# A change to a kernel

A Trainium2 kernel in Tile. Each change is traced through the code before it is run; then its result is given, and at the end why.

## The inputs

From the reference program:

~~~python
D_MODEL = 1024
BATCH = 1
SEQ = 256
DEPTH = 1
D_RNN = 1024
RNN_BLOCKS = 16
RNN_BW = D_RNN // RNN_BLOCKS
CONV_W = 4
LRU_C = 8.0
N_HEADS = 16
N_KV = 4
HEAD_DIM = 64
GROUP = N_HEADS // N_KV
WINDOW = 128
BLOCK_Q = 128
Q_DIM = N_HEADS * HEAD_DIM
KV_DIM = N_KV * HEAD_DIM
N_EXPERTS = 32
TOP_K = 4
D_FF = 1024
SWIGLU_LIMIT = 7.0
SWIGLU_ALPHA = 1.702
MOE_BLOCK = 128
EPS = 1e-6
SPLITS = (D_RNN, D_RNN, Q_DIM, KV_DIM, KV_DIM, D_MODEL, D_MODEL)
D_IN = sum(SPLITS)
kernel_name = "hybrid_rglru_swa_sink_moe_block"
_drawn_inputs = setup_inputs
def setup_inputs(seed: int = 0) -> dict:
    key = jax.random.key(seed)
    ks = jax.random.split(key, 24)
    f32 = jnp.float32
    L = DEPTH
    def nrm(k, shape, scale):
        return jax.random.normal(k, shape, f32) * scale
    def gain(k, shape):
        return 1.0 + 0.05 * jax.random.normal(k, shape, f32)
    u = jax.random.uniform(ks[12], (L, D_RNN), f32, 0.9, 0.999)
    sig = u ** (1.0 / LRU_C)
    rg_lambda = jnp.log(sig) - jnp.log1p(-sig)
    return {
        "x": nrm(ks[0], (BATCH, SEQ, D_MODEL), 1.0),
        "c": nrm(ks[1], (BATCH, D_MODEL), 1.0),
        "w_ada": nrm(ks[2], (L, D_MODEL, 6 * D_MODEL), 0.5 * D_MODEL ** -0.5),
        "b_ada": nrm(ks[3], (L, 6 * D_MODEL), 0.02),
        "norm_pre_mix": gain(ks[4], (L, D_MODEL)),
        "norm_post_mix": gain(ks[5], (L, D_MODEL)),
        "norm_pre_ffn": gain(ks[6], (L, D_MODEL)),
        "norm_post_ffn": gain(ks[7], (L, D_MODEL)),
        "w_in": nrm(ks[8], (L, D_MODEL, D_IN), D_MODEL ** -0.5),
        "b_in": nrm(ks[9], (L, D_IN), 0.02),
        "conv_w": nrm(ks[10], (L, CONV_W, D_RNN), CONV_W ** -0.5),
        "conv_b": nrm(ks[11], (L, D_RNN), 0.02),
        "rg_w_a": nrm(ks[13], (L, RNN_BLOCKS, RNN_BW, RNN_BW), RNN_BW ** -0.5),
        "rg_b_a": nrm(ks[14], (L, D_RNN), 0.02),
        "rg_w_x": nrm(ks[15], (L, RNN_BLOCKS, RNN_BW, RNN_BW), RNN_BW ** -0.5),
        "rg_b_x": nrm(ks[16], (L, D_RNN), 0.02),
        "rg_lambda": rg_lambda,
        "attn_sinks": nrm(ks[17], (L, N_HEADS), 0.5),
        "w_o_rnn": nrm(ks[18], (L, D_RNN, D_MODEL), D_RNN ** -0.5),
        "w_o_attn": nrm(ks[19], (L, Q_DIM, D_MODEL), Q_DIM ** -0.5),
        "w_out": nrm(ks[20], (L, D_MODEL, D_MODEL), D_MODEL ** -0.5),
        "router_w": nrm(ks[21], (L, D_MODEL, N_EXPERTS), D_MODEL ** -0.5),
        "router_b": nrm(ks[22], (L, N_EXPERTS), 0.01),
        "moe_w1": nrm(jax.random.fold_in(ks[23], 0), (L, N_EXPERTS, D_MODEL, 2 * D_FF), D_MODEL ** -0.5),
        "moe_b1": nrm(jax.random.fold_in(ks[23], 1), (L, N_EXPERTS, 2 * D_FF), 0.02),
        "moe_w2": nrm(jax.random.fold_in(ks[23], 2), (L, N_EXPERTS, D_FF, D_MODEL), D_FF ** -0.5),
        "moe_b2": nrm(jax.random.fold_in(ks[23], 3), (L, N_EXPERTS, D_MODEL), 0.02),
    }
def setup_inputs(seed=0):
    import zlib
    import numpy as np
    out = dict(_drawn_inputs(seed))
    spreads = {}
    factors = {'norm_post_ffn': 4.123,
     'rg_b_a': 8.0,
     'rg_b_x': 8.0,
     'attn_sinks': 4.331,
     'router_b': 3.359,
     'moe_b1': 8.0,
     'moe_b2': 8.0}
    for name, (base, spread) in spreads.items():
        noise = np.random.default_rng([zlib.crc32(name.encode()), seed]).standard_normal(out[name].shape)
        drawn = base * np.exp(spread * noise) if base else spread * noise
        out[name] = __import__('jax').numpy.asarray(drawn.astype(out[name].dtype))
    for name, factor in factors.items():
        out[name] = (out[name] * factor).astype(out[name].dtype)
    return out
~~~

## The kernel

This version passes the check below.

~~~python
import math
from contextlib import ExitStack
import concourse.bass as bass
import concourse.tile as tile
from concourse import mybir
from concourse._compat import with_exitstack
F32 = mybir.dt.float32
I32 = mybir.dt.int32
AF = mybir.ActivationFunctionType
OP = mybir.AluOpType
AX = mybir.AxisListType
ENG = mybir.EngineType
P = 128
D = 1024
S = 256
KC = D // P
NH = 16
E = 32
CAP = 64
NR = S // CAP
EPS = 1e-6
LIMIT = 7.0
ALPHA = 1.702
RING = 15
AGAIN = 6
NEG = -1.0e30
BIG = 3.0e38
VEC = {}
_o = 0
for _n, _w in (("b_ada", 48), ("n_pre_mix", 8), ("n_post_mix", 8), ("n_pre_ffn", 8), ("n_post_ffn", 8),
               ("b_xr", 8), ("b_gr", 8), ("b_q", 8), ("b_k", 2), ("b_ga_r", 8), ("b_ga_a", 8),
               ("cw0", 8), ("cw1", 8), ("cw2", 8), ("cw3", 8), ("cb", 8), ("rba", 8), ("rbx", 8), ("lam", 8)):
    VEC[_n] = (_o, _w)
    _o += _w
NVEC = _o
ROWS = {"v": (0, 256), "sink": (256, 16), "rb": (272, 32)}
NROW = 304
@with_exitstack
def tile_hybrid_block(ctx: ExitStack, tc: tile.TileContext, x_in, xT, c, vecs, rows, w_ada, w_g1, w_qk, w_v, w_gate,
                      w_bd, w_or, w_oa, w_o, w_router, w1, b1, w2, b2, out):
    nc = tc.nc
    consts = ctx.enter_context(tc.tile_pool(name="consts", bufs=1))
    big = ctx.enter_context(tc.tile_pool(name="big", bufs=1))
    ring = ctx.enter_context(tc.tile_pool(name="ring", bufs=RING))
    sm = ctx.enter_context(tc.tile_pool(name="sm", bufs=2))
    psum = ctx.enter_context(tc.tile_pool(name="psum", bufs=1, space=bass.MemoryType.PSUM))
    before_experts = ExitStack()
    tmp = before_experts.enter_context(tc.tile_pool(name="tmp", bufs=12))
    ctx.enter_context(tc.manual_schedule())
    def wtile(src, shape, queue=nc.sync):
        t = ring.tile([P] + list(shape), F32, name="w", tag="w")
        queue.dma_start(out=t, in_=src)
        return t
    def rtile(shape, name):
        return ring.tile([P] + list(shape), F32, name=name, tag="w")
    def t2(shape=(512,), parts=P, name="t2"):
        return tmp.tile([parts] + list(shape), F32, name=name, tag="t2")
    def bank(tag, shape=(512,), parts=P):
        return psum.tile([parts] + list(shape), F32, name="bank_" + tag, tag=tag, bufs={"p": 3, "a": 5}[tag])
    cb = rtile((D,), "cb")
    nc.sync.dma_start(out=cb, in_=bass.AP(tensor=c.tensor, offset=c.offset, ap=[[0, P], [1, D]]))
    wada = [ring.tile([P, 2, D], F32, name="w", tag="w")]
    for n in range(2):
        nc.sync.dma_start(out=wada[0][:, n], in_=w_ada[0, :, n])
    vec = consts.tile([P, NVEC], F32, name="vec")
    nc.scalar.dma_start(out=vec, in_=vecs)
    x = big.tile([P, 2, D], F32, name="x", tag="x")
    for t in range(2):
        nc.sync.dma_start(out=x[:, t], in_=x_in[:, t])
    def v(name, j=None):
        o, w = VEC[name]
        return vec[:, o:o + w] if j is None else vec[:, o + j:o + j + 1]
    eps = consts.tile([P, 1], F32, name="eps")
    nc.vector.memset(eps, EPS)
    sc_ = rtile((D,), "sc_")
    nc.scalar.activation(sc_, cb, AF.Sigmoid)
    warm = consts.tile([P, 1], F32, name="warm")
    nc.scalar.activation(warm, eps, AF.Sqrt)
    nd0 = consts.tile([P, P], F32, name="nd0")
    nc.gpsimd.iota(nd0, pattern=[[1, P]], base=0, channel_multiplier=-1, allow_small_or_imprecise_dtypes=True)
    ident = consts.tile([P, P], F32, name="ident")
    nc.vector.tensor_scalar(ident, nd0, 0.0, None, op0=OP.is_equal)
    ones = consts.tile([P, P], F32, name="ones")
    nc.vector.memset(ones, 1.0)
    before = consts.tile([P, P], F32, name="before")
    nc.vector.tensor_scalar(before, nd0, 0.0, None, op0=OP.is_gt)
    nc.vector.tensor_tensor(sc_, cb, sc_, op=OP.mult)
    ada = consts.tile([P, 48], F32, name="ada")
    def ada_dot(wt, n, j):
        nc.vector.scalar_tensor_tensor(wt[:, n], wt[:, n], 1.0, sc_, op0=OP.mult, op1=OP.mult,
                                       accum_out=ada[:, j:j + 1])
    def rstd(ss, n):
        r = sm.tile([P, 2], F32, name="rs")
        nc.scalar.activation(r[:, :n], ss, AF.Sqrt, bias=eps, scale=1.0 / D)
        nc.vector.reciprocal(r[:, :n], r[:, :n])
        return r
    ssq = consts.tile([P, 2], F32, name="ssq")
    scb = consts.tile([P, KC], F32, name="scb")
    ada_dot(wada[0], 0, 0)
    ada_dot(wada[0], 1, 8)
    junk = rtile((2, D), "junk")
    nc.scalar.activation(junk[:, 0], x[:, 0], AF.Square, accum_out=ssq[:, 0:1])
    nc.vector.scalar_tensor_tensor(junk[:, 1], x[:, 1], 1.0, x[:, 1], op0=OP.mult, op1=OP.mult,
                                   accum_out=ssq[:, 1:2])
    rt = rstd(ssq, 2)
    rb = bank("p", (S,))
    for t in range(2):
        nc.tensor.transpose(rb[:, t * P:(t + 1) * P], rt[:, t:t + 1].to_broadcast([P, P]), ident)
    r1 = t2((S,))
    nc.scalar.activation(r1, rb, AF.Copy)
    o_, _ = VEC["b_ada"]
    nc.vector.tensor_scalar(scb, vec[:, o_ + 8:o_ + 16], 1.0, None, op0=OP.add)
    hT = big.tile([P, KC, S], F32, name="hT", tag="h")
    am = consts.tile([P, KC], F32, name="am")
    xr = big.tile([P, KC, S + 3], F32, name="xr", tag="A")
    nc.vector.memset(xr[:, :, 0:3], 0.0)
    g1b = [bank("p") for _ in range(3)] + [bank("a") for _ in range(5)]
    for k in range(KC):
        nc.sync.dma_start(out=hT[:, k], in_=xT[:, k])
        if k:
            wada.append(wtile(w_ada[k], (2, D)))
            ada_dot(wada[k], 0, k)
            ada_dot(wada[k], 1, 8 + k)
        wt = rtile((2048,), "w")
        for h in range(2):
            nc.sync.dma_start(out=wt[:, h * D:(h + 1) * D], in_=w_g1[k, :, h * D:(h + 1) * D])
        nc.vector.scalar_tensor_tensor(am[:, k:k + 1], ada[:, 8 + k:9 + k], scb[:, k:k + 1], v("n_pre_mix", k),
                                       op0=OP.add, op1=OP.mult)
        nc.vector.scalar_tensor_tensor(hT[:, k], hT[:, k], am[:, k:k + 1], r1, op0=OP.mult, op1=OP.mult)
        nc.vector.tensor_scalar(hT[:, k], hT[:, k], ada[:, k:k + 1], vec[:, o_ + k:o_ + k + 1], op0=OP.add,
                                op1=OP.add)
        for f in range(16):
            nc.tensor.matmul(g1b[f // 2][:, (f % 2) * S:(f % 2 + 1) * S], wt[:, f * P:(f + 1) * P], hT[:, k],
                             start=k == 0 and f % 2 == 0, stop=k == KC - 1, skip_group_check=True)
        if k == 1:
            row = consts.tile([P, NROW], F32, name="row")
            nc.scalar.dma_start(out=row, in_=bass.AP(tensor=rows.tensor, offset=rows.offset, ap=[[0, P], [1, NROW]]))
            rw = consts.tile([P, KC, E], F32, name="rw")
            nc.scalar.dma_start(out=rw, in_=w_router)
            wbd = wtile(w_bd, (2, KC, P), nc.scalar)
    iota = consts.tile([P, S], F32, name="iota")
    nc.gpsimd.iota(iota, pattern=[[1, S]], base=0, channel_multiplier=0, allow_small_or_imprecise_dtypes=True)
    kmq = t2((S,), name="kmq")
    nc.gpsimd.iota(kmq, pattern=[[1, S]], base=-P, channel_multiplier=-1, allow_small_or_imprecise_dtypes=True)
    nc.gpsimd.affine_select(out=nd0, in_=nd0, pattern=[[-1, P]], compare_op=OP.is_ge, fill=NEG, base=0,
                            channel_multiplier=1)
    nd1 = consts.tile([P, S], F32, name="nd1")
    nc.gpsimd.affine_select(out=nd1, in_=kmq, pattern=[[-1, S]], compare_op=OP.is_ge, fill=NEG, base=P,
                            channel_multiplier=1)
    nc.gpsimd.affine_select(out=nd1, in_=nd1, pattern=[[1, S]], compare_op=OP.is_ge, fill=NEG, base=-1,
                            channel_multiplier=-1)
    lt = consts.tile([P, 4, 8], F32, name="lt")
    nc.scalar.activation(lt[:, 0], v("lam"), AF.Abs)
    nc.scalar.activation(lt[:, 0], lt[:, 0], AF.Exp, scale=-1.0)
    nc.vector.tensor_scalar(lt[:, 1], lt[:, 0], 2.0, None, op0=OP.add)
    nc.vector.reciprocal(lt[:, 1], lt[:, 1])
    nc.vector.tensor_tensor(lt[:, 0], lt[:, 0], lt[:, 1], op=OP.mult)
    nc.vector.tensor_tensor(lt[:, 1], lt[:, 0], lt[:, 0], op=OP.mult)
    nc.vector.tensor_scalar(lt[:, 2], lt[:, 1], 1.0 / 17, 1.0 / 15, op0=OP.mult, op1=OP.add)
    for n in (13, 11, 9, 7, 5, 3, 1):
        nc.vector.tensor_tensor(lt[:, 2], lt[:, 2], lt[:, 1], op=OP.mult)
        nc.vector.tensor_scalar(lt[:, 2], lt[:, 2], 1.0 / n, None, op0=OP.add)
    nc.vector.scalar_tensor_tensor(lt[:, 2], lt[:, 2], 2.0, lt[:, 0], op0=OP.mult, op1=OP.mult)
    nc.vector.tensor_scalar(lt[:, 3], v("lam"), -1.0, 0.0, op0=OP.mult, op1=OP.max)
    nc.vector.tensor_tensor(lt[:, 2], lt[:, 2], lt[:, 3], op=OP.add)
    nc.vector.tensor_scalar(lt[:, 3], lt[:, 2], -8.0, None, op0=OP.mult)
    nc.vector.tensor_scalar(lt[:, 0], lt[:, 2], 8.0, None, op0=OP.mult)
    gr = big.tile([P, KC, S], F32, name="gr", tag="gr")
    qT = big.tile([P, KC, S], F32, name="qT", tag="q")
    kT = big.tile([P, 2, S], F32, name="kT", tag="k")
    vv = big.tile([P, 2, S], F32, name="vv", tag="v")
    def mm_pair(wt, rhs):
        b = bank("p", (2, S))
        for n in range(2):
            for k in range(KC):
                nc.tensor.matmul(b[:, n], wt[:, n, k], rhs[:, k], start=k == 0, stop=k == KC - 1)
        return b
    def mm_q(i):
        return mm_pair(wtile(w_qk[i], (2, KC, P)), hT)
    def ev_k(b):
        for n in range(2):
            nc.vector.tensor_scalar(kT[:, n], b[:, n], v("b_k", n), None, op0=OP.add)
    def ev_q(i, b):
        for n in range(2):
            nc.vector.tensor_scalar(qT[:, 2 * i + n], b[:, n], v("b_q", 2 * i + n), 0.125, op0=OP.add, op1=OP.mult)
    def mm_v():
        wt = wtile(w_v, (KC, S))
        b = bank("p", (2, S))
        for t in range(2):
            for k in range(KC):
                nc.tensor.matmul(b[:, t], hT[:, k, t * P:(t + 1) * P], wt[:, k], start=k == 0, stop=k == KC - 1)
        return b
    def ev_v(b):
        nc.vector.tensor_tensor(vv, b, row[:, None, 0:256].to_broadcast([P, 2, S]), op=OP.add)
    mgate = {}
    def mm_gate(i):
        return mm_pair(wtile(w_gate[i], (2, KC, P)), hT)
    def ev_gate(i, b):
        if i % 4 == 0:
            mgate[i // 4] = big.tile([P, KC, S], F32, name="mgate", tag="A" if i >= 4 else "sgr")
        for n in range(2):
            f = 2 * (i % 4) + n
            nc.vector.tensor_scalar(mgate[i // 4][:, f], b[:, n], v("b_ga_a" if i >= 4 else "b_ga_r", f), None,
                                    op0=OP.add)
    late = {}
    def ada_load(j):
        late[j] = wtile(w_ada[j], (2, D))
    def ada_run(j):
        for n in range(2):
            ada_dot(late[j], n, 2 * j + n)
    U = {}
    def conv(u):
        t = rtile((4, 2, S), "rnn")
        U[u] = [t[:, i] for i in range(4)]
        xc = U[u][0]
        for n in range(2):
            f = 2 * u + n
            nc.vector.tensor_scalar(xc[:, n], xr[:, f, 0:S], v("cw0", f), v("cb", f), op0=OP.mult, op1=OP.add)
            for w in range(1, 4):
                nc.vector.scalar_tensor_tensor(xc[:, n], xr[:, f, w:w + S], v(f"cw{w}", f), xc[:, n],
                                               op0=OP.mult, op1=OP.add)
    def rnn_gates(u):
        xc, r_, i_, a_ = U[u]
        ba, bx = bank("a", (2, S)), bank("a", (2, S))
        for n in range(2):
            f = 2 * u + n
            nc.tensor.matmul(ba[:, n], wbd[:, 0, f], xc[:, n], start=True, stop=True)
            nc.tensor.matmul(bx[:, n], wbd[:, 1, f], xc[:, n], start=True, stop=True)
        for n in range(2):
            f = 2 * u + n
            nc.scalar.activation(r_[:, n], ba[:, n], AF.Sigmoid, bias=v("rba", f))
            nc.scalar.activation(i_[:, n], bx[:, n], AF.Sigmoid, bias=v("rbx", f))
        nc.gpsimd.tensor_tensor(i_, xc, i_, op=OP.mult)
    def gelu(u):
        g = gr[:, 2 * u:2 * u + 2]
        z = t2((2, S))
        nc.vector.tensor_tensor(z, g, g, op=OP.mult)
        nc.vector.tensor_scalar(z, z, 0.044715, 1.0, op0=OP.mult, op1=OP.add)
        nc.gpsimd.tensor_tensor(z, z, g, op=OP.mult)
        nc.scalar.activation(z, z, AF.Sigmoid, scale=2.0 * math.sqrt(2.0 / math.pi))
        nc.gpsimd.tensor_tensor(g, z, g, op=OP.mult)
    def decay(u):
        xc, r_, i_, a_ = U[u]
        for n in range(2):
            f = 2 * u + n
            nc.scalar.activation(a_[:, n], r_[:, n], AF.Exp, scale=lt[:, 3, f:f + 1])
            nc.scalar.activation(r_[:, n], r_[:, n], AF.Tanh, scale=lt[:, 0, f:f + 1])
    def decay2(u):
        xc, r_, i_, a_ = U[u]
        z = t2((2, S))
        nc.vector.tensor_tensor(z, a_, a_, op=OP.mult)
        nc.vector.scalar_tensor_tensor(r_, z, 1.0, r_, op0=OP.add, op1=OP.mult)
    def mult_sqrt(u):
        nc.scalar.activation(U[u][1], U[u][1], AF.Sqrt)
    def scan(u):
        xc, r_, i_, a_ = U[u]
        nc.vector.memset(r_[:, :, 0:1], 1.0)
        nc.vector.tensor_tensor(i_, i_, r_, op=OP.mult)
        for n in range(2):
            nc.vector.tensor_tensor_scan(xc[:, n], a_[:, n], i_[:, n], 0.0, op0=OP.mult, op1=OP.add)
        g = gr[:, 2 * u:2 * u + 2]
        nc.vector.tensor_tensor(g, g, xc, op=OP.mult)
    slopes = [2.0 ** (-8.0 * (h + 1) / NH) for h in range(NH)]
    sink = row[:, 256:272]
    STEPS = ((0, (0, 1, 2, 3)), (1, (0, 1)), (1, (2, 3)))
    hold, mxs, nms, ess, dens = {}, {}, {}, {}, {}
    def att_mm(pr, st):
        blk, gs = STEPS[st]
        n = P * (blk + 1)
        bb = [bank("a", (len(gs), n)) for _ in range(2)]
        for i, g in enumerate(gs):
            for half in range(2):
                hs = slice(half * 64, (half + 1) * 64)
                nc.tensor.matmul(bb[half][:, i], qT[hs, pr * 4 + g, blk * P:(blk + 1) * P], kT[hs, pr, 0:n],
                                 start=True, stop=True)
        return bb
    def att_tile(pr, half, blk, g0):
        return hold[pr, half][:, blk + g0 // 2].rearrange("p (g n) -> p g n", n=P * (blk + 1))
    def att_max(pr, st, bb):
        if st == 0:
            for half in range(2):
                hold[pr, half] = rtile((3, 512), "att")
            mxs[pr] = sm.tile([P, 2, 8], F32, name="mx")
        blk, gs = STEPS[st]
        n = P * (blk + 1)
        nd = nd0 if blk == 0 else nd1
        for half in range(2):
            t = att_tile(pr, half, blk, gs[0])
            for i, g in enumerate(gs):
                nc.vector.scalar_tensor_tensor(t[:, i], nd[:, :n], slopes[pr * 8 + half * 4 + g], bb[half][:, i],
                                               op0=OP.mult, op1=OP.add)
            nc.vector.tensor_reduce(mxs[pr][:, blk, half * 4 + gs[0]:half * 4 + gs[0] + len(gs)], t, axis=AX.X,
                                    op=OP.max)
        if st == 2:
            skp = sink[:, None, pr * 8:pr * 8 + 8].to_broadcast([P, 2, 8])
            nms[pr], ess[pr], dens[pr] = [sm.tile([P, 2, 8], F32, name=n_) for n_ in ("nm", "es", "den")]
            nc.vector.tensor_tensor(mxs[pr], mxs[pr], skp, op=OP.max)
            nc.vector.tensor_scalar(nms[pr], mxs[pr], -1.0, None, op0=OP.mult)
            nc.vector.tensor_tensor(ess[pr], nms[pr], skp, op=OP.add)
    def att_exp(pr):
        nc.scalar.activation(ess[pr], ess[pr], AF.Exp)
        for half in range(2):
            for blk, gs in STEPS:
                t = att_tile(pr, half, blk, gs[0])
                for i, g in enumerate(gs):
                    h = half * 4 + g
                    nc.scalar.activation(t[:, i], t[:, i], AF.Exp, bias=nms[pr][:, blk, h:h + 1],
                                         accum_out=dens[pr][:, blk, h:h + 1])
    def att_norm(pr):
        den = dens[pr]
        nc.vector.tensor_tensor(den, den, ess[pr], op=OP.add)
        nc.vector.reciprocal(den, den)
        for blk, gs in STEPS:
            for half in range(2):
                t = att_tile(pr, half, blk, gs[0])
                h = half * 4 + gs[0]
                nc.gpsimd.tensor_tensor(t, t, den[:, blk, h:h + len(gs), None].to_broadcast(list(t.shape)), op=OP.mult)
    def att_turn(pr, blk):
        pTs = {}
        for kb in range(blk + 1):
            for half in range(2):
                b = bank("a", (4, P))
                for g in range(4):
                    t = att_tile(pr, half, blk, 0 if blk == 0 else g // 2 * 2)
                    gi = g if blk == 0 else g % 2
                    nc.tensor.transpose(b[:, g], t[:, gi, kb * P:(kb + 1) * P], ident)
                pT = pTs[kb, half] = t2((4, P))
                if half == 0:
                    nc.scalar.activation(pT, b, AF.Copy)
                else:
                    nc.vector.tensor_copy(pT, b)
        return pTs
    def att_apply(pr, blk, pTs):
        o = bank("a", (4, P))
        for kb in range(blk + 1):
            for half in range(2):
                kv = pr * 2 + half
                nc.tensor.matmul(o[half * 64:(half + 1) * 64], vv[:, kb, kv * 64:(kv + 1) * 64], pTs[kb, half],
                                 start=kb == 0, stop=kb == blk)
        nc.scalar.activation(qT[:, pr * 4:pr * 4 + 4, blk * P:(blk + 1) * P], o, AF.Copy)
    bk = mm_q(0)
    for f in range(8):
        b_ = g1b[f // 2][:, (f % 2) * S:(f % 2 + 1) * S]
        nc.scalar.activation(xr[:, f, 3:], b_, AF.Identity, bias=v("b_xr", f))
        b_ = g1b[4 + f // 2][:, (f % 2) * S:(f % 2 + 1) * S]
        nc.vector.tensor_scalar(gr[:, f], b_, v("b_gr", f), None, op0=OP.add)
    conv(0)
    ev_k(bk)
    b0 = mm_q(1)
    rnn_gates(0)
    conv(1)
    ev_q(0, b0)
    b0 = mm_q(2)
    rnn_gates(1)
    conv(2)
    ev_q(1, b0)
    b0 = mm_q(3)
    rnn_gates(2)
    conv(3)
    gelu(0)
    ev_q(2, b0)
    s0 = att_mm(0, 0)
    b0 = mm_q(4)
    rnn_gates(3)
    att_max(0, 0, s0)
    gelu(1)
    ev_q(3, b0)
    s0 = att_mm(0, 1)
    b0 = mm_v()
    att_max(0, 1, s0)
    gelu(2)
    gelu(3)
    ev_v(b0)
    s0 = att_mm(0, 2)
    ada_load(8)
    b0 = mm_gate(0)
    att_max(0, 2, s0)
    att_exp(0)
    s0 = att_mm(1, 0)
    ada_run(8)
    ev_gate(0, b0)
    ada_load(9)
    b0 = mm_gate(1)
    att_max(1, 0, s0)
    for u in range(4):
        decay(u)
    s0 = att_mm(1, 1)
    ada_run(9)
    ev_gate(1, b0)
    ada_load(10)
    b0 = mm_gate(2)
    att_norm(0)
    att_max(1, 1, s0)
    s0 = att_mm(1, 2)
    ada_run(10)
    ev_gate(2, b0)
    ada_load(11)
    b0 = mm_gate(3)
    att_max(1, 2, s0)
    decay2(0)
    decay2(1)
    ev_gate(3, b0)
    att_exp(1)
    p00 = att_turn(0, 0)
    b0 = mm_gate(4)
    decay2(2)
    decay2(3)
    for u in range(4):
        mult_sqrt(u)
    att_apply(0, 0, p00)
    ev_gate(4, b0)
    att_norm(1)
    p01 = att_turn(0, 1)
    b0 = mm_gate(5)
    ada_run(11)
    scan(0)
    ada_load(12)
    att_apply(0, 1, p01)
    ev_gate(5, b0)
    p10 = att_turn(1, 0)
    ada_load(13)
    b0 = mm_gate(6)
    scan(1)
    scan(2)
    att_apply(1, 0, p10)
    ev_gate(6, b0)
    p11 = att_turn(1, 1)
    ada_load(14)
    b0 = mm_gate(7)
    scan(3)
    ada_run(12)
    att_apply(1, 1, p11)
    ev_gate(7, b0)
    for m_ in mgate.values():
        for i in range(2):
            nc.scalar.activation(m_[:, 4 * i:4 * i + 4], m_[:, 4 * i:4 * i + 4], AF.Sigmoid)
    mg = big.tile([P, KC, S], F32, name="mg", tag="h")
    todo = list(range(13, 24))
    nxt = 15
    for i in range(4):
        m = mg[:, 2 * i:2 * i + 2]
        t = t2((2, S))
        br = mm_pair(wtile(w_or[i], (2, KC, P)), gr)
        for _ in range(2):
            if nxt < 24:
                ada_load(nxt)
                nxt += 1
        ba = mm_pair(wtile(w_oa[i], (2, KC, P)), qT)
        if nxt < 24:
            ada_load(nxt)
            nxt += 1
        for _ in range(2 if i else 1):
            ada_run(todo.pop(0))
        nc.vector.tensor_tensor(m, mgate[0][:, 2 * i:2 * i + 2], br, op=OP.mult)
        ada_run(todo.pop(0))
        nc.vector.tensor_tensor(t, mgate[1][:, 2 * i:2 * i + 2], ba, op=OP.mult)
        nc.gpsimd.tensor_tensor(m, m, t, op=OP.add)
    wo = [wtile(w_o[i], (2, D)) for i in range(4)]
    gm = consts.tile([P, KC], F32, name="gm")
    a2 = consts.tile([P, KC], F32, name="a2")
    gf = consts.tile([P, KC], F32, name="gf")
    nc.vector.tensor_tensor(ada[:, 16:48], ada[:, 16:48], vec[:, o_ + 16:o_ + 48], op=OP.add)
    nc.vector.tensor_tensor(gm, ada[:, 16:24], v("n_post_mix"), op=OP.mult)
    nc.vector.scalar_tensor_tensor(a2, ada[:, 32:40], 1.0, v("n_pre_ffn"), op0=OP.add, op1=OP.mult)
    nc.vector.tensor_tensor(gf, ada[:, 40:48], v("n_post_ffn"), op=OP.mult)
    def spread(dst, col):
        for i in range(2):
            b = bank("p")
            for n in range(4):
                k = 4 * i + n
                nc.tensor.transpose(b[:, n * P:(n + 1) * P], col[:, k:k + 1].to_broadcast([P, P]), ident)
            nc.scalar.activation(dst(i), b, AF.Copy)
    rws = big.tile([P, 2, D], F32, name="rws", tag="gr")
    sh2 = ada[:, 24:32]
    b2s = [big.tile([E, 512], F32, name="b2s", tag=tag) for tag in ("k", "v")]
    for i in range(2):
        nc.scalar.dma_start(out=b2s[i], in_=b2[:, i * 512:(i + 1) * 512])
    b1s = consts.tile([P, 512], F32, name="b1s")
    nc.scalar.dma_start(out=b1s, in_=b1)
    ht = big.tile([P, 2, D], F32, name="ht", tag="q")
    h2T = big.tile([P, 2, KC, P], F32, name="h2T", tag="A")
    lg = consts.tile([P, 2, E + 4], F32, name="lg")
    nc.gpsimd.memset(lg[:, :, E:], -BIG)
    top = consts.tile([P, 2, 8], F32, name="top")
    mk = consts.tile([P, 2, E + 4], F32, name="mk")
    nv = consts.tile([P, 2], F32, name="nv")
    gate = consts.tile([P, 2, E], F32, name="gate")
    mask = consts.tile([P, 2, E], F32, name="mask")
    pos = consts.tile([P, 2, E], F32, name="pos")
    den_g = consts.tile([P, 2], F32, name="den_g")
    sums = consts.tile([P, 2, 4], F32, name="sums")
    part = consts.tile([P, 2, 2], F32, name="part")
    cnt = consts.tile([1, E], I32, name="cnt")
    mixb = {(t, h): bank("a") for t in (1, 0) for h in range(2)}
    def halves(h):
        return slice(h * 512, (h + 1) * 512)
    def w_out(t, h, ks=range(KC)):
        for k in ks:
            nc.tensor.matmul(mixb[t, h], mg[:, k, t * P:(t + 1) * P], wo[k // 2][:, k % 2, halves(h)],
                             start=k == 0, stop=k == KC - 1)
        if ks[-1] == KC - 1:
            square(mixb[t, h], t, h)
    def square(src, t, i):
        j = t2()
        nc.scalar.activation(j, src, AF.Square, accum_out=sums[:, t, i:i + 1])
        if i % 2 == 0:
            nc.vector.tensor_scalar(part[:, t, i // 2:i // 2 + 1], sums[:, t, i:i + 1], 1.0 / D, EPS, op0=OP.mult,
                                    op1=OP.add)
    def rstd2(t, i):
        r = sm.tile([P, 1], F32, name="rs2")
        nc.scalar.activation(r, sums[:, t, i + 1:i + 2], AF.Sqrt, bias=part[:, t, i // 2:i // 2 + 1], scale=1.0 / D)
        nc.vector.reciprocal(r, r)
        return r
    def residual(t):
        r = rstd2(t, 0)
        for h in range(2):
            m = t2()
            nc.vector.scalar_tensor_tensor(m, mixb[t, h], r, rws[:, 0, halves(h)], op0=OP.mult, op1=OP.mult)
            nc.vector.tensor_tensor(x[:, t, halves(h)], x[:, t, halves(h)], m, op=OP.add)
            square(x[:, t, halves(h)], t, 2 + h)
    def norm2(t):
        r = rstd2(t, 2)
        for h in range(2):
            s = halves(h)
            nc.vector.scalar_tensor_tensor(ht[:, t, s], x[:, t, s], r, rws[:, 1, s], op0=OP.mult, op1=OP.mult)
    def turn_h2(t, h):
        b = bank("p", (4, P))
        for n in range(4):
            nc.tensor.transpose(b[:, n], ht[:, t, (4 * h + n) * P:(4 * h + n + 1) * P], ident)
        nc.vector.tensor_tensor(h2T[:, t, 4 * h:4 * h + 4], b, sh2[:, 4 * h:4 * h + 4, None].to_broadcast([P, 4, P]),
                                op=OP.add)
    def logits(t, h, lb):
        for k in range(4 * h, 4 * h + 4):
            nc.tensor.matmul(lb, h2T[:, t, k], rw[:, k], start=k == 0, stop=k == KC - 1)
    def choose(t, lb):
        nc.vector.tensor_tensor(lg[:, t, :E], lb, row[:, 272:304], op=OP.add)
        nc.vector.max(out=top[:, t], in_=lg[:, t, :E])
        nc.vector.tensor_scalar(nv[:, t:t + 1], top[:, t, 0:1], -1.0, None, op0=OP.mult)
        nc.vector.memset(top[:, t, 4:8], -BIG)
        nc.vector.match_replace(out=mk[:, t], in_to_replace=top[:, t], in_values=lg[:, t], imm_value=BIG)
        nc.vector.tensor_scalar(mask[:, t], mk[:, t, :E], 1.0e38, None, op0=OP.is_ge)
    def number(t):
        pb = bank("p", (E,))
        nc.tensor.matmul(pb, before, mask[:, t], start=True, stop=t == 0)
        if t:
            nc.tensor.matmul(pb, ones, mask[:, 0], start=False, stop=True)
        nc.vector.scalar_tensor_tensor(pos[:, t], pb, 1.0, mask[:, t], op0=OP.add, op1=OP.mult)
        nc.vector.tensor_scalar(pos[:, t], pos[:, t], -1.0, None, op0=OP.add)
    def weigh():
        for t in range(2):
            nc.scalar.activation(gate[:, t], lg[:, t, :E], AF.Exp, bias=nv[:, t:t + 1])
        for t in range(2):
            nc.vector.scalar_tensor_tensor(gate[:, t], gate[:, t], 1.0, mask[:, t], op0=OP.mult, op1=OP.mult,
                                           accum_out=den_g[:, t:t + 1])
        nc.vector.reciprocal(den_g, den_g)
        for t in range(2):
            nc.vector.tensor_scalar(gate[:, t], gate[:, t], den_g[:, t:t + 1], None, op0=OP.mult)
    xgs = {}
    def slots(b, t, out):
        nc.vector.tensor_tensor(out, iota[:, None, 0:CAP].to_broadcast([P, 4, CAP]),
                                pos[:, t, 4 * b:4 * b + 4, None].to_broadcast([P, 4, CAP]), op=OP.is_equal)
    def gather(b, i, ts=range(2), ps=None):
        if b not in xgs:
            pms = t3("pm", (2, 4, CAP))
            for t in range(2):
                slots(b, t, pms[:, t])
            xgs[b] = (big.tile([P, KC, 4, CAP], F32, name="xg", tag="A" if b % 2 else "gr"), pms)
        xg, pms = xgs[b]
        if ps is None:
            ps = bank("p", (2, 4 * CAP))
        for n in range(2):
            f = 2 * i + n
            for t in ts:
                nc.tensor.matmul(ps[:, n], ht[:, t, f * P:(f + 1) * P], pms[:, t].rearrange("p a b -> p (a b)"),
                                 start=t == 0 and n == 0 if len(ts) == 1 else t == 0, stop=t == 1,
                                 skip_group_check=len(ts) == 1)
        if ts[-1] == 1:
            for n in range(2):
                f = 2 * i + n
                nc.scalar.activation(xg[:, f].rearrange("p e s -> p (e s)"), ps[:, n], AF.Identity, bias=sh2[:, f:f + 1])
        return ps
    w_out(0, 0)
    spread(lambda i: rws[:, 0, halves(i)], gm)
    w_out(0, 1, range(0, 4))
    spread(lambda i: rws[:, 1, halves(i)], a2)
    nc.scalar.activation(warm, eps, AF.Sqrt)
    w_out(0, 1, range(4, 8))
    residual(0)
    norm2(0)
    w_out(1, 0)
    turn_h2(0, 0)
    turn_h2(0, 1)
    w_out(1, 1, range(0, 2))
    lb0 = bank("p", (E,))
    logits(0, 0, lb0)
    logits(0, 1, lb0)
    choose(0, lb0)
    w_out(1, 1, range(2, 6))
    number(0)
    order = [(E // 2 + i) % E for i in range(E)]
    b0 = order[0] // 4
    pm0 = t2((2, 4, CAP))
    slots(b0, 0, pm0[:, 0])
    w_out(1, 1, range(6, 8))
    residual(1)
    xgs[b0] = (None, pm0)
    pss = [gather(b0, i, (0,), bank("a", (2, 4 * CAP))) for i in range(4)]
    norm2(1)
    turn_h2(1, 0)
    turn_h2(1, 1)
    lb1 = bank("p", (E,))
    logits(1, 0, lb1)
    logits(1, 1, lb1)
    choose(1, lb1)
    number(1)
    slots(b0, 1, pm0[:, 1])
    nb = bank("p", (E,), 1)
    for t in range(2):
        nc.tensor.matmul(nb, ones[:, 0:1], mask[:, t], start=t == 0, stop=t == 1)
    nc.vector.tensor_copy(cnt, nb)
    xgs[b0] = (big.tile([P, KC, 4, CAP], F32, name="xg", tag="A" if b0 % 2 else "gr"), pm0)
    before_experts.close()
    tmp2 = ctx.enter_context(tc.tile_pool(name="tmp2", bufs=1))
    tagged = {"pg": 2, "G": 2, "pm1": 2}
    def t3(tag, shape=(512,)):
        return tmp2.tile([P] + list(shape), F32, name=tag, tag=tag, bufs=tagged.get(tag, 1))
    def gather1(e, r):
        pms = []
        for t in range(2):
            pm = t3("pm1", (CAP,))
            nc.vector.tensor_scalar(pm, iota[:, r * CAP:(r + 1) * CAP], pos[:, t, e:e + 1], None, op0=OP.is_equal)
            pms.append(pm)
        ps = bank("p")
        for t in range(2):
            for h in range(2):
                nc.tensor.matmul(ps[h * 64:(h + 1) * 64], pms[t], ht[:, t, halves(h)], start=t == 0, stop=t == 1)
        xs = t3("ys")
        nc.scalar.activation(xs, ps, AF.Copy)
        xg = t3("xg1", (4, 2, 64))
        nc.vector.tensor_tensor(xg, turned(xs).rearrange("p j (h s) -> p j h s", h=2),
                                sh2.rearrange("p (h j) -> p j h", h=2)[:, :, :, None].to_broadcast([P, 4, 2, 64]),
                                op=OP.add)
        return xg
    def first(e, xk, w1t, ks=range(KC), bb=None):
        bb = bb or (bank("a"), bank("a"))
        for k in ks:
            for i, o in enumerate(bb):
                for h in range(2):
                    c0 = i * D + h * 512
                    nc.tensor.matmul(o[h * 64:(h + 1) * 64], xk(k), w1t[k][:, c0:c0 + 512], start=k == 0, stop=False)
        if ks[-1] == KC - 1:
            for i, o in enumerate(bb):
                for h in range(2):
                    c0 = 4 * e + 2 * i + h
                    nc.tensor.matmul(o[h * 64:(h + 1) * 64], ident[:, c0:c0 + 1].to_broadcast([P, CAP]), b1s,
                                     start=False, stop=True)
        return bb
    def swiglu(bb, more=""):
        g, l = bb
        gl, s, li = t3("gl"), t3("s"), t3("li" + more)
        nc.vector.tensor_scalar(gl, g, LIMIT, None, op0=OP.min)
        nc.scalar.activation(s, gl, AF.Sigmoid, scale=ALPHA)
        nc.vector.tensor_scalar(li, l, LIMIT, -LIMIT, op0=OP.min, op1=OP.max)
        nc.vector.scalar_tensor_tensor(li, li, 1.0, gl, op0=OP.add, op1=OP.mult)
        nc.vector.tensor_tensor(li, li, s, op=OP.mult)
        return li
    def turned(li):
        ps = bank("p", (4, P))
        for j in range(4):
            nc.tensor.transpose(ps[:, j], li[:, j * P:(j + 1) * P], ident)
        return ps
    def turn(li, aT):
        nc.scalar.activation(aT, turned(li), AF.Copy)
    def marks(e, r):
        pg = t3("pg1" if r else "pg", (2, 2, CAP))
        for t in range(2):
            nc.vector.tensor_scalar(pg[:, t], iota[:, None, r * CAP:(r + 1) * CAP].to_broadcast([P, 2, CAP]),
                                    pos[:, t, e:e + 1], gate[:, t, e:e + 1], op0=OP.is_equal, op1=OP.mult)
        return pg
    def spots(pg, tag="G"):
        ps = bank("p", (2, P))
        for t in range(2):
            nc.tensor.transpose(ps[:, t], pg[:, t].rearrange("p a b -> p (a b)"), ident)
        G = t3(tag, (S,))
        nc.scalar.activation(G, ps.rearrange("p a b -> p (a b)"), AF.Copy)
        return G
    def second(aT, w2t):
        y = bank("a")
        for k in range(KC):
            lhs = aT[:, k % 4, (k // 4) * 64:(k // 4 + 1) * 64]
            for h in range(2):
                nc.tensor.matmul(y[h * 64:(h + 1) * 64], lhs, w2t[k // 2][:, k % 2, halves(h)],
                                 start=k == 0, stop=k == KC - 1)
        ys = t3("ys")
        nc.scalar.activation(ys, y, AF.Copy)
        return ys
    def combine(G, ys):
        for t in range(2):
            bb = [bank("p") for _ in range(2)]
            for h in range(2):
                nc.tensor.matmul(bb[h], G[h * 64:(h + 1) * 64, t * P:(t + 1) * P], ys[h * 64:(h + 1) * 64],
                                 start=True, stop=True)
            for h in range(2):
                d = ff[:, t, halves(h)]
                nc.vector.tensor_tensor(d, d, bb[h], op=OP.add)
    def gates_turned():
        ps = bank("p", (S,), E)
        for t in range(2):
            nc.tensor.transpose(ps[:, t * P:(t + 1) * P], gate[:, t], ident)
        gT = t3("G", (S,))
        nc.vector.tensor_copy(gT[:E], ps)
        return gT
    def bias2(gT):
        for t in range(2):
            for h in range(2):
                b = bank("p")
                nc.tensor.matmul(b, gT[:E, t * P:(t + 1) * P], b2s[h], start=True, stop=True)
                nc.scalar.activation(ff[:, t, halves(h)], b, AF.Copy)
    engines = [ENG.PE, ENG.Activation, ENG.DVE]
    def more(n, r, body):
        with tc.If(n > r * CAP):
            body(r)
            if r + 1 < NR:
                more(n, r + 1, body)
    def w1_load(e, queue=nc.sync, spaces=()):
        ts = []
        for k in range(KC):
            if k < KC - len(spaces):
                ts.append(wtile(w1[e, k], (2 * D,), queue))
            else:
                t = big.tile([P, 2 * D], F32, name="w", tag=spaces[k - KC])
                queue.dma_start(out=t, in_=w1[e, k])
                ts.append(t)
        return ts
    def w2_load(e, queue=nc.sync):
        return [wtile(w2[e, k], (2, D), queue) for k in range(4)]
    def first_more(e, r, w1t):
        if r == 1:
            spare[:] = [bank("a"), bank("a")]
        x1 = gather1(e, r)
        first(e, lambda k: x1[:, k % 4, k // 4], w1t, bb=spare)
        turn(swiglu(spare, "1"), held[e % 2, r])
    def second_more(e, r, w2t):
        G = spots(marks(e, r), "G1")
        combine(G, second(held[e % 2, r], w2t))
    held, act, num, w1ts, w2ts, spare = {}, {}, {}, {}, {}, []
    e = order[0]
    w1ts[e] = w1_load(e)
    bb = None
    xk = lambda e: lambda k: xgs[e // 4][0][:, k, e % 4]
    gather(b0, 0, (1,), pss[0])
    gather(b0, 1, (1,), pss[1])
    bb = first(e, xk(e), w1ts[e], range(0, 2))
    gather(b0, 2, (1,), pss[2])
    bb = first(e, xk(e), w1ts[e], range(2, 4), bb)
    gather(b0, 3, (1,), pss[3])
    bb = first(e, xk(e), w1ts[e], range(4, 8), bb)
    weigh()
    act[e] = swiglu(bb)
    for n in range(1, E + 1):
        p_ = order[n - 1]
        if n == 1:
            gT = gates_turned()
        pg = marks(p_, 0)
        if n < E:
            e = order[n]
            w1ts[e] = w1_load(e, spaces=("sgr", "h", "A") if n == 1 else ())
            bb = first(e, xk(e), w1ts[e])
            if n >= AGAIN:
                num[e] = nc.values_load(cnt[:, e:e + 1], engines=engines, min_val=0, max_val=S,
                                        skip_runtime_bounds_check_because="a count of the tokens")
                more(num[e], 1, lambda r: first_more(e, r, w1ts[e]))
        w2ts[p_] = w2_load(p_)
        aT = t3("aT", (4, P))
        turn(act[p_], aT)
        G = spots(pg)
        if n < E:
            act[e] = swiglu(bb)
        if n == 1:
            ff = big.tile([P, 2, D], F32, name="ff", tag="h")
            bias2(gT)
            ht4 = big.tile([P, 4, 4, P], F32, name="held", tag="sgr")
            held.update({(0, r): big.tile([P, 4, P], F32, name="held", tag="kv"[r - 1]) for r in (1, 2)})
            held.update({pr: ht4[:, i] for i, pr in enumerate(((0, 3), (1, 1), (1, 2), (1, 3)))})
        ys = second(aT, w2ts[p_])
        if n < E - 4:
            for i in (0, 1) if n == 1 else (n % 4,):
                gather(order[n - n % 4 + 4] // 4, i)
        combine(G, ys)
        if n > AGAIN:
            more(num[p_], 1, lambda r: second_more(p_, r, w2ts[p_]))
    for e in order[:AGAIN]:
        again = nc.values_load(cnt[:, e:e + 1], engines=engines + [ENG.SP], min_val=0, max_val=S,
                               skip_runtime_bounds_check_because="a count of the tokens")
        with tc.If(again > CAP):
            w1t, w2t = w1_load(e, nc.scalar), w2_load(e, nc.scalar)
            def rest(r):
                first_more(e, r, w1t)
                second_more(e, r, w2t)
            rest(1)
            more(again, 2, rest)
    gfr = [t3("li1"), t3("xg1")]
    spread(lambda i: gfr[i], gf)
    for t in range(2):
        for h in range(2):
            j = t3("gl" if h else "s")
            nc.scalar.activation(j, ff[:, t, halves(h)], AF.Square, accum_out=sums[:, t, h:h + 1])
        nc.vector.tensor_scalar(part[:, t, 0:1], sums[:, t, 0:1], 1.0 / D, EPS, op0=OP.mult, op1=OP.add)
        r = rstd2(t, 0)
        for h in range(2):
            s = halves(h)
            o = t3("aT" if h else "ys")
            nc.vector.scalar_tensor_tensor(o, ff[:, t, s], r, gfr[h], op0=OP.mult, op1=OP.mult)
            nc.vector.tensor_tensor(o, o, x[:, t, s], op=OP.add)
            nc.sync.dma_start(out=out[t * P:(t + 1) * P, s], in_=o)
def kernel(**inputs):
    import numpy as np
    import concourse.bacc as bacc
    from concourse.bass_utils import run_bass_kernel_spmd
    a = {k: np.asarray(z)[0] if k != "c" else np.asarray(z) for k, z in inputs.items()}
    def cols(z):
        return z.reshape(-1, P).T
    heads = []
    for pr in range(2):
        for g in range(4):
            heads += [8 * pr + g, 8 * pr + 4 + g]
    perm = np.concatenate([np.arange(h * 64, h * 64 + 64) for h in heads])
    w_in, b_in = a["w_in"], a["b_in"]
    cut = np.cumsum([0, D, D, D, 256, 256, D, D])
    wi = [w_in[:, cut[i]:cut[i + 1]] for i in range(7)]
    bi = [b_in[cut[i]:cut[i + 1]] for i in range(7)]
    wi[2], bi[2] = wi[2][:, perm], bi[2][perm]
    def pairs(w):
        n = w.shape[1] // 256
        return w.reshape(KC, P, n, 2, P).transpose(2, 1, 3, 0, 4)
    ada_order = [j for k in range(8) for j in (k, 8 + k)] + list(range(16, 48))
    w_ada = a["w_ada"].T.reshape(48, P, D)[ada_order].reshape(24, 2, P, D).transpose(0, 2, 1, 3)
    vecs = np.concatenate([cols(z) for z in (
        a["b_ada"], a["norm_pre_mix"], a["norm_post_mix"], a["norm_pre_ffn"], a["norm_post_ffn"],
        bi[0], bi[1], bi[2], bi[3], bi[5], bi[6], a["conv_w"][0], a["conv_w"][1], a["conv_w"][2], a["conv_w"][3],
        a["conv_b"], a["rg_b_a"], a["rg_b_x"], a["rg_lambda"])], axis=1)
    rows = np.concatenate([bi[4], a["attn_sinks"], a["router_b"]])[None]
    bd = np.zeros((P, 2, KC, P), np.float32)
    for i, nme in enumerate(("rg_w_a", "rg_w_x")):
        z = a[nme]
        for j in range(16):
            s = (j % 2) * 64
            bd[s:s + 64, i, j // 2, s:s + 64] = z[j]
    apart = lambda z: np.concatenate([z[..., 0::2], z[..., 1::2]], axis=-1)
    arrays = {
        "x": a["x"].reshape(2, P, D).transpose(1, 0, 2),
        "xT": a["x"].T.reshape(KC, P, S).transpose(1, 0, 2),
        "c": a["c"],
        "vecs": vecs,
        "rows": rows,
        "w_ada": w_ada,
        "w_g1": np.concatenate([wi[0], wi[1]], axis=1).reshape(KC, P, 2048),
        "w_qk": np.concatenate([pairs(wi[3]), pairs(wi[2])], axis=0),
        "w_v": wi[4].reshape(KC, P, S).transpose(1, 0, 2),
        "w_gate": np.concatenate([pairs(wi[5]), pairs(wi[6])], axis=0),
        "w_bd": bd,
        "w_or": pairs(a["w_o_rnn"]),
        "w_oa": pairs(a["w_o_attn"][perm]),
        "w_o": a["w_out"].reshape(4, 2, P, D).transpose(0, 2, 1, 3),
        "w_router": a["router_w"].reshape(KC, P, E).transpose(1, 0, 2),
        "w1": apart(a["moe_w1"]).reshape(E, KC, P, 2 * D),
        "b1": apart(a["moe_b1"]).reshape(4 * E, 512),
        "w2": a["moe_w2"].reshape(E, 4, 2, P, D).transpose(0, 1, 3, 2, 4),
        "b2": a["moe_b2"],
    }
    arrays = {f"in_{k}_dram": np.ascontiguousarray(z) for k, z in arrays.items()}
    nc = bacc.Bacc("TRN2", target_bir_lowering=False, num_devices=1)
    args = [nc.dram_tensor(k, z.shape, F32, kind="ExternalInput").ap() for k, z in arrays.items()]
    args.append(nc.dram_tensor("out_0_dram", (S, D), F32, kind="ExternalOutput").ap())
    with tile.TileContext(nc) as tc:
        tile_hybrid_block(tc, *args)
    r = run_bass_kernel_spmd(nc, [arrays], core_ids=[0])
    return r.results[0]["out_0_dram"][None]
~~~

## The check

Each version is built for the chip and then run in the instruction-level simulator with its race detector on. The run must end, and the outputs must be finite and agree with the reference within bounds. A version can fail by a data race, a semaphore race, a deadlock, NaN or inf, wrong values, a read of memory that it has not written, or a refusal by the build. The simulator fills memory that was never written with NaN and refuses most reads of bytes that still belong to an earlier tile. Tile gives a tile its slot at its first write; tiles of one tag take their slots in the order in which the code first writes them, while other ready work may be reordered; a deadlock over slots is found when the kernel is built.

## Change 1, to the kernel above

~~~diff
--- before.py
+++ after.py
@@ -70,11 +70,11 @@
     def v(name, j=None):
         o, w = VEC[name]
         return vec[:, o:o + w] if j is None else vec[:, o + j:o + j + 1]
-    eps = consts.tile([P, 1], F32, name="eps")
+    eps_warm = consts.tile([P, 2], F32, name="eps")
+    eps, warm = eps_warm[:, 0:1], eps_warm[:, 1:2]
     nc.vector.memset(eps, EPS)
     sc_ = rtile((D,), "sc_")
     nc.scalar.activation(sc_, cb, AF.Sigmoid)
-    warm = consts.tile([P, 1], F32, name="warm")
     nc.scalar.activation(warm, eps, AF.Sqrt)
     nd0 = consts.tile([P, P], F32, name="nd0")
     nc.gpsimd.iota(nd0, pattern=[[1, P]], base=0, channel_multiplier=-1, allow_small_or_imprecise_dtypes=True)
@@ -684,14 +684,16 @@
         G = t3(tag, (S,))
         nc.scalar.activation(G, ps.rearrange("p a b -> p (a b)"), AF.Copy)
         return G
-    def second(aT, w2t):
-        y = bank("a")
-        for k in range(KC):
+    def second(aT, w2t, ks=range(KC), y=None, tag="ys"):
+        y = y or bank("a")
+        for k in ks:
             lhs = aT[:, k % 4, (k // 4) * 64:(k // 4 + 1) * 64]
             for h in range(2):
                 nc.tensor.matmul(y[h * 64:(h + 1) * 64], lhs, w2t[k // 2][:, k % 2, halves(h)],
                                  start=k == 0, stop=k == KC - 1)
-        ys = t3("ys")
+        if ks[-1] < KC - 1:
+            return y
+        ys = t3(tag)
         nc.scalar.activation(ys, y, AF.Copy)
         return ys
     def combine(G, ys):
@@ -782,37 +784,60 @@
             ht4 = big.tile([P, 4, 4, P], F32, name="held", tag="sgr")
             held.update({(0, r): big.tile([P, 4, P], F32, name="held", tag="kv"[r - 1]) for r in (1, 2)})
             held.update({pr: ht4[:, i] for i, pr in enumerate(((0, 3), (1, 1), (1, 2), (1, 3)))})
+        if n == E:
+            break
+        if n - 1 >= AGAIN:
+            more(num[p_], 1, lambda r: second_more(p_, r, w2ts[p_]))
         ys = second(aT, w2ts[p_])
         if n < E - 4:
             for i in (0, 1) if n == 1 else (n % 4,):
                 gather(order[n - n % 4 + 4] // 4, i)
-        combine(G, ys)
-        if n > AGAIN:
-            more(num[p_], 1, lambda r: second_more(p_, r, w2ts[p_]))
-    for e in order[:AGAIN]:
-        again = nc.values_load(cnt[:, e:e + 1], engines=engines + [ENG.SP], min_val=0, max_val=S,
-                               skip_runtime_bounds_check_because="a count of the tokens")
-        with tc.If(again > CAP):
-            w1t, w2t = w1_load(e, nc.scalar), w2_load(e, nc.scalar)
-            def rest(r):
-                first_more(e, r, w1t)
-                second_more(e, r, w2t)
-            rest(1)
-            more(again, 2, rest)
-    gfr = [t3("li1"), t3("xg1")]
-    spread(lambda i: gfr[i], gf)
+        if n < E - 1:
+            combine(G, ys)
+        else:
+            before_last = G, ys
+    gfr = rtile((2, 512), "gfr")
+    spread(lambda i: gfr[:, i], gf)
+    nc.scalar.activation(warm, eps, AF.Sqrt)
+    low = min(order[:AGAIN])
+    most = consts.tile([1, 1], I32, name="most")
+    nc.vector.tensor_reduce(most, cnt[:, low:low + AGAIN], axis=AX.X, op=OP.max)
+    every = engines + [ENG.SP]
+    some = nc.values_load(most, engines=every, min_val=0, max_val=S,
+                          skip_runtime_bounds_check_because="a count of the tokens")
+    with tc.If(some > CAP):
+        for e in order[:AGAIN]:
+            again = nc.values_load(cnt[:, e:e + 1], engines=every, min_val=0, max_val=S,
+                                   skip_runtime_bounds_check_because="a count of the tokens")
+            with tc.If(again > CAP):
+                w1t, w2t = w1_load(e, nc.scalar), w2_load(e, nc.scalar)
+                def rest(r):
+                    first_more(e, r, w1t)
+                    second_more(e, r, w2t)
+                rest(1)
+                more(again, 2, rest)
+    more(num[p_], 1, lambda r: second_more(p_, r, w2ts[p_]))
+    y = second(aT, w2ts[p_], range(0, 2))
+    combine(*before_last)
+    y = second(aT, w2ts[p_], range(2, 4), y)
+    ys = second(aT, w2ts[p_], range(4, 8), y, "li1")
+    os = {(t, h): t3(tag) for (t, h), tag in zip(((0, 0), (0, 1), (1, 0), (1, 1)), ("ys", "xg1", "aT", "li"))}
+    combine(G, ys)
     for t in range(2):
         for h in range(2):
             j = t3("gl" if h else "s")
             nc.scalar.activation(j, ff[:, t, halves(h)], AF.Square, accum_out=sums[:, t, h:h + 1])
+    for t, h in ((0, 0), (0, 1), (1, 0)):
+        nc.gpsimd.tensor_tensor(os[t, h], ff[:, t, halves(h)], gfr[:, h], op=OP.mult)
+    for t in range(2):
         nc.vector.tensor_scalar(part[:, t, 0:1], sums[:, t, 0:1], 1.0 / D, EPS, op0=OP.mult, op1=OP.add)
         r = rstd2(t, 0)
+        if t:
+            nc.vector.tensor_tensor(os[1, 1], ff[:, 1, halves(1)], gfr[:, 1], op=OP.mult)
         for h in range(2):
-            s = halves(h)
-            o = t3("aT" if h else "ys")
-            nc.vector.scalar_tensor_tensor(o, ff[:, t, s], r, gfr[h], op0=OP.mult, op1=OP.mult)
-            nc.vector.tensor_tensor(o, o, x[:, t, s], op=OP.add)
-            nc.sync.dma_start(out=out[t * P:(t + 1) * P, s], in_=o)
+            o = os[t, h]
+            nc.vector.scalar_tensor_tensor(o, o, r, x[:, t, halves(h)], op0=OP.mult, op1=OP.add)
+            (nc.sync if h else nc.scalar).dma_start(out=out[t * P:(t + 1) * P, halves(h)], in_=o)
 def kernel(**inputs):
     import numpy as np
     import concourse.bacc as bacc
~~~

### Trace

1. Hunks in order.
- `eps`/`warm` become columns 0 and 1 of one [P, 2] tile in `consts`.
- `second` gains `ks`, `y` and `tag`. A partial call returns the open PSUM bank (tag "a"), and the copy goes to `t3(tag)`.
- Loop: at n = 32 it breaks after `G`. `more(... second_more ...)` moves ahead of `second`. At n = 31 `combine` is put off as `before_last = G, ys`.
- `gfr` moves from tags "li1"/"xg1" to one ring tile (tag "w"). Another warming `Sqrt` is added.
- New `most` [1,1] I32, a `tensor_reduce` max and `some`; the six-expert repeat sits inside `If(some > CAP)`.
- After the Ifs: the last expert's `more`, `second` in three parts, both `combine` calls.
- `os` takes tags ys, xg1, aT, li. The tail multiplies by `gfr` on GpSimd or VectorE, then applies r and x. Output DMAs alternate between the scalar and sync queues.

2. `eps_warm`. The memset writes column 0. `activation(warm, eps, AF.Sqrt)` writes column 1 and reads column 0. The added warming call reads column 0 again, already written. `rstd` reads `eps` as a [P,1] bias. Disjoint bytes, each written before its read: closed.

3. `second` with defaults: k runs 0 to 7, `start` at k = 0, `stop` at k = 7, `ks[-1] < 7` is false, so the copy follows. In parts: range(0,2) opens the group at k = 0, range(2,4) continues, and range(4,8) stops. The two halves write partitions 0-63 and 64-127, which are different quadrants, so neither start clears the other's bits. `combine(*before_last)` uses "p" banks between them and leaves the "a" bank alone. `y or bank("a")` asks for a tile's truth value; the tile class is not printed, so nothing is concluded there.

4. Moved `second_more` in the loop. Old guard `n > AGAIN` is n ≥ 7; new guard `n - 1 >= AGAIN` is also n ≥ 7. At n = 7, p_ = order[6], whose `num` was loaded at n = 6. At n = 31, p_ = order[30], also present. Inside it, `second` takes tag "ys" (one buffer), and `combine` reads it before the outer `second` writes the next. The outer `aT` stays live across the If, but `second_more` reads `held` and makes no new "aT". "G" has two buffers and the If uses "G1". A middle trip, n = 15, has the same pattern. Closed.

5. Break at n = 32. p_ = order[31]; before the break come `pg`, `w2ts[p_] = w2_load(p_)`, `aT`, `turn` and `G`. Their readers, `second(aT, w2ts[p_], ...)` and `combine(G, ys)`, now come after the large If. Tiles live across that If:
- four ring tiles of `w2ts[order[31]]`;
- `aT` (tag "aT", one buffer);
- both `G` tiles (those of `order[30]` and `order[31]`, two buffers);
- `ys` of `order[30]` (tag "ys", one buffer);
- `gfr`, one ring tile.

6. Does the ring hold the repeat now? RING = 15. The w1 tiles of order[31] have their last reads in `first` and `first_more` at n = 31, so they free. On entering the If, live "w" tiles are 4 + 1 = 5. Then `w1t, w2t = w1_load(e, nc.scalar), w2_load(e, nc.scalar)`: `w1_load` with `spaces=()` takes 8 ring tiles and `w2_load` takes 4. Running total: 5 + 8 = 13, then w2t[0] is the 14th, w2t[1] the 15th, and w2t[2] would be the 16th; the total wanted is 17.

7. Can a slot come free before w2t[2] is first written? The w2ts tiles of order[31] are read in `more(num[p_], ...)` and `second`, both after the If. `gfr` is read in the tail. w1t is read by `first_more` in `rest(1)` and in `more(again, 2, rest)`, both written after the w2t loads in the same block. w2t[0] and w2t[1] are read still later, in `second_more`. The loads also sit on the Activation queue, and `first_more` needs Activation for `nc.scalar.activation(xs, ps, AF.Copy)`. A load waiting there holds back the very work that would release w1t. Work after the If cannot move into it, since the If is scheduled as one unit. The wait has no exit. In the former code the last w2ts were consumed before the repeat and `gfr` was not in the ring: 12 of 15 were needed, which fitted.

8. Does tag "ys" give a second cycle? At n = 31, `ys = second(...)` writes the single "ys" slot. Its reader is `combine(*before_last)`, after the If. The n = 32 trip touches no "ys". Inside the If, `first_more` calls `gather1`, which does `xs = t3("ys")` and writes it from PSUM. `tagged` has no entry for "ys", so `bufs=1`. That write needs the release of the `ys` of `order[30]`, which needs a combine behind the If, which in turn needs the If to end. This is an independent cycle, the same in form, and it would remain even if the ring were large enough. The last expert's `more(num[p_], ...)` also asks for "ys" through `second`, and for "ys" through `gather1` only in `first_more`; it too stands ahead of the deferred combine.

9. Does the data decide it, if no expert among order[:6] passes 64 tokens? No: slots and releases are assigned over all the instructions traced, branch bodies included, and a slot cycle is found while building.

10. Remaining places. `order[:6]` is 16..21, so `low` = 16 and `cnt[:, 16:22]` is the right range, written by `tensor_copy(cnt, nb)`. The max of counts up to 256 is exact in fp32. `most` is written before the loads of its value. The `os` multiplies on GpSimd have SBUF operands only, so no PSUM access. `os` tag "ys" follows the first combine, and the last ys uses "li1", free by then. `out = o*r + x` with o = ff*gf equals the former product. The three early `os` tiles are filled before use, and os[1,1] is filled at t = 1 before its read. Output DMAs from scalar and sync write different regions. `gfr` replaces two 2 KiB tiles by a slot already allotted; growth is small.

11. Weighing. Two certain slot cycles exist: 17 ring tiles wanted of 15 at w2t[2] (met first), and the one-buffer "ys" held by the deferred combine. Both stand on every schedule and precede any value check. The only item that could come earlier is the truth test on a tile, which the printed lines do not settle. The forecast is a deadlock over slots, reported by the build.

Verdict before the run: it deadlocks (chance of passing: 3 in 100).

### Result

The version deadlocked.

~~~text
DeadlockException: Deadlock detected!
Tile w_14118 (needed by I-14110, BassTileConditionalBlock from kernel.py::808) is waiting for a slot of tag 'w' (without tag= or offset=, a tile's tag is its name) of pool 'ring' (bufs=15); only 5 of that tag's slots are held (by gfr_14088, w_14068, w_14070, w_14072, w_14074), but this control-flow block can't start until as many are free as its body uses.
If the tiles on a line above must be live at the same time, raise bufs= for their tag or give some of them another tag.
  line 900, in kernel: with tile.TileContext(nc) as tc:
~~~

## Why change 1 failed

Another version passed the same check. Against the failing version:

~~~diff
--- before.py
+++ after.py
@@ -788,7 +788,7 @@
             break
         if n - 1 >= AGAIN:
             more(num[p_], 1, lambda r: second_more(p_, r, w2ts[p_]))
-        ys = second(aT, w2ts[p_])
+        ys = second(aT, w2ts[p_], tag="ys" if n < E - 1 else "pm")
         if n < E - 4:
             for i in (0, 1) if n == 1 else (n % 4,):
                 gather(order[n - n % 4 + 4] // 4, i)
@@ -806,16 +806,19 @@
     some = nc.values_load(most, engines=every, min_val=0, max_val=S,
                           skip_runtime_bounds_check_because="a count of the tokens")
     with tc.If(some > CAP):
+        wt = [rtile((2, D), "w") for _ in range(KC)]
         for e in order[:AGAIN]:
             again = nc.values_load(cnt[:, e:e + 1], engines=every, min_val=0, max_val=S,
                                    skip_runtime_bounds_check_because="a count of the tokens")
             with tc.If(again > CAP):
-                w1t, w2t = w1_load(e, nc.scalar), w2_load(e, nc.scalar)
-                def rest(r):
-                    first_more(e, r, w1t)
-                    second_more(e, r, w2t)
-                rest(1)
-                more(again, 2, rest)
+                for k in range(KC):
+                    nc.scalar.dma_start(out=wt[k].rearrange("p a b -> p (a b)"), in_=w1[e, k])
+                first_more(e, 1, [t.rearrange("p a b -> p (a b)") for t in wt])
+                more(again, 2, lambda r: first_more(e, r, [t.rearrange("p a b -> p (a b)") for t in wt]))
+                for k in range(4):
+                    nc.scalar.dma_start(out=wt[k], in_=w2[e, k])
+                second_more(e, 1, wt)
+                more(again, 2, lambda r: second_more(e, r, wt))
     more(num[p_], 1, lambda r: second_more(p_, r, w2ts[p_]))
     y = second(aT, w2ts[p_], range(0, 2))
     combine(*before_last)
~~~

The change moves the last expert's `second(aT, w2ts[p_], ...)` behind the repeat block. The four `w2ts[p_]` tiles then stay live across `with tc.If(some > CAP)`. `gfr = rtile((2, 512), "gfr")` adds a fifth ring tile, last read in the tail. These are the five holders that the message lists: gfr_14088 and four `w` tiles.

Of `RING = 15`, ten slots remain. Each expert in the body asks for `w1_load` (8) plus `w2_load` (4), which is 12, and all 12 are live together because `more(again, 2, rest)` reads both sets. The message gives the rule: the block cannot start until as many slots are free as its body uses. The holders' readers come after the block, so nothing frees them. Data do not matter.

The kernel before the change had the same loads. They were protected because `second` and `combine` of the last expert stood before the repeat and `gfr` used tags "li1" and "xg1", so 12 of 15 sufficed.

The repair allocates eight `wt` tiles, runs every `first_more` round, then loads w2 into four of the same tiles: 5 + 8 = 13. That is a cure. Its other edit, `tag="ys" if n < E - 1 else "pm"`, takes the tile awaiting the deferred `combine` off the single "ys" slot that `gather1` and `second` use inside the block.

On a chip. The build stops while the instructions are being ordered, so no program exists and nothing reaches a chip.

The trace in hindsight. Steps 5 to 7 decided it: five tiles held, twelve wanted by one expert alone, seventeen against fifteen, and the message names those same five holders. One point is off. Step 11 puts the stop "at w2t[2] (met first)", as step 6 does by counting up to the 16th tile; by the message the block never starts, since 10 slots are free and its body uses more (one expert alone takes 12). Step 8's "ys" cycle is a second fault that the message does not report (not run on its own); the passing version no longer has it, because that tile takes tag "pm". Step 9's claim that untaken branches still count is borne out. Step 3 left `y or bank("a")` open; the passing version keeps that line, so it builds. Step 5's list leaves out the `held` rows of `order[31]`, which is expert 15: its `second_more` now reads `held[1, r]` after the repeat, whose `first_more` writes the same rows for experts 17, 19 and 21. Where expert 15 and one of those both pass 64 tokens, the values would be wrong; the passing version keeps this order, so its pass shows only that the checked run did not expose it.

To carry over. When a tile's last read is moved behind a `tc.If`, look, for every tag the body uses, for slots held across the block by tiles that the body does not use; where there are any, add to them the number of tiles of that tag that the block's body uses in all, nested blocks included, and compare with `bufs`.
